# A change to a kernel

A Trainium2 kernel in raw Bass. Each change is traced through the code before it is run; then its result is given, and at the end why.

## The inputs

From the reference program:

~~~python
D_MODEL = 1024
BATCH = 1
SEQ = 256
DEPTH = 2
EPS = 1e-6
NEG_INF = -1e30
FORCE_SCORE = 1e9
HEAD_DIM = 64
ATT_SCALE = HEAD_DIM ** -0.5
NSA_HEADS = 8
NSA_KV_GROUPS = 2
NSA_HPG = NSA_HEADS // NSA_KV_GROUPS
CMP_LEN = 32
CMP_STRIDE = 16
CMP_HIDDEN = 2 * HEAD_DIM
SEL_LEN = 64
SEL_TOPN = 16
WINDOW = 512
NSA_QBLOCK = 64
SB_HEADS = 8
SB_QBLOCK = 128
NSA_Q_W = NSA_HEADS * HEAD_DIM
NSA_KV_W = NSA_KV_GROUPS * HEAD_DIM
NSA_GATE_W = 3 * NSA_HEADS
SB_W = SB_HEADS * HEAD_DIM
ATT_SPLIT_W = [NSA_Q_W] + [NSA_KV_W] * 6 + [NSA_GATE_W] + [SB_W] * 3
ATT_IN_W = sum(ATT_SPLIT_W)
ATT_OUT_W = NSA_Q_W + SB_W
HGRN_EXPAND = 128
HGRN_HEADS = D_MODEL // HGRN_EXPAND
HGRN_DK = HGRN_EXPAND
HGRN_W = HGRN_HEADS * HGRN_DK
HGRN_DV = D_MODEL // HGRN_HEADS
HGRN_CHUNK = 64
REC_IN_W = 2 * HGRN_W + 2 * HGRN_HEADS * HGRN_DV
MOE_GROUPS = 4
MOE_EPG = 8
MOE_EXPERTS = MOE_GROUPS * MOE_EPG
MOE_TOPK = 2
MOE_FF = 256
N_ATT = (DEPTH + 1) // 2
N_REC = DEPTH // 2
~~~

The reference program's inputs, by name, type and shape:

~~~text
x: float32 [1, 256, 1024]
norm_mix: float32 [2, 1024]
norm_ffn: float32 [2, 1024]
att_w_in: float32 [1, 1024, 2840]
att_w_out: float32 [1, 1024, 1024]
cmp_pe_k: float32 [1, 32, 64]
cmp_w1_k: float32 [1, 2048, 128]
cmp_w2_k: float32 [1, 128, 64]
cmp_pe_v: float32 [1, 32, 64]
cmp_w1_v: float32 [1, 2048, 128]
cmp_w2_v: float32 [1, 128, 64]
rec_w_in: float32 [1, 1024, 4096]
rec_lb_logits: float32 [2, 1024]
rec_gnorm: float32 [1, 128]
rec_w_out: float32 [1, 1024, 1024]
moe_w_grp: float32 [2, 1024, 4]
moe_b_grp: float32 [2, 4]
moe_w_exp: float32 [2, 1024, 32]
moe_b_exp: float32 [2, 32]
moe_w_gate: float32 [2, 32, 1024, 256]
moe_w_up: float32 [2, 32, 1024, 256]
moe_w_down: float32 [2, 32, 256, 1024]
final_norm: float32 [1024]
~~~

## The kernel

This version passes the check below. Parts that the changes do not touch are left out, as marked.

~~~python
from contextlib import ExitStack
import concourse.bass as bass
from concourse import mybir
F32 = mybir.dt.float32
F32R = mybir.dt.float32r
I32 = mybir.dt.int32
ALU = mybir.AluOpType
ACT = mybir.ActivationFunctionType
AX = mybir.AxisListType
P = 128
T = 256
TT = T // P
D = 1024
KD = D // P
# ... lines 15 to 17 left out
DH = 64
# ... lines 19 to 27 left out
GR, EPG = 4, 8
NE = GR * EPG
# ... lines 30 to 33 left out
NQ = NE // QE
# ... lines 35 to 77 left out
class Chain:
    def __init__(self, eng, semaphore, base=0):
        self.eng, self.semaphore, self.base, self.n = eng, semaphore, base, 0
    def __call__(self, ins):
        self.n += 1
        ins.then_inc(self.semaphore, 1)
# ... lines 84 to 106 left out
def hybrid_trunk(nc, x, norm_mix, norm_ffn, att_w_in, att_w_out, cmp_pe_k, cmp_w1_k, cmp_w2_k, cmp_pe_v,
                 cmp_w1_v, cmp_w2_v, rec_w_in, rec_lb_logits, rec_gnorm, rec_w_out, moe_w_grp, moe_b_grp,
                 moe_w_exp, moe_b_exp, moe_w_gate, moe_w_up, moe_w_down, final_norm, out):
    ctx = ExitStack()
    with ctx:
        address = {}
        def sb(name, shape, dt=F32):
            address[name] = (nc.sbuf_base + 31) // 32 * 32
            return ctx.enter_context(nc.sbuf_tensor(name, shape, dt))
# ... lines 116 to 121 left out
        ring = sb("ring", [P, NU, UW])
        h = sb("h", [P, TT, D])
        xg = sb("xg", [P, TT, D])
        xT = sb("xT", [P, KD, T])
        xg_parts = xg[:, :, :].rearrange("p t (k j) -> p t k j", k=KD)
        gain = sb("gain", [P, D])
        ident = sb("ident", [P, P])
        ones = sb("ones", [P, P])
        earlier = sb("earlier", [P, P])
        iota_slot = sb("iota_slot", [P, CAP])
        rank = sb("rank", [P, NE])
        iota_i = sb("iota_i", [P, NE], I32)
        norm_sum = sb("norm_sum", [P, 2 * NL + 1, TT])
        norm_part = sb("norm_part", [P, 2, TT, 4])
# ... lines 136 to 143 stand in the diff
        member = sb("member", [P, TT, NE])
        slot_of = sb("slot_of", [P, TT, NE])
        share = sb("share", [P, TT, NE])
        weight = sb("weight", [P, 2, TT])
        passes_f = sb("passes_f", [P, PASS_MAX])
        passes = [sb(f"passes{l}", [1, 1], I32) for l in range(NL)]
        lb_rows = sb("lb_rows", [P, P])[:, :]
        gnorm = sb("gnorm", [P, RV])[:, :]
        arena_t = sb("arena", [P, 19600])
# ... lines 153 to 158 stand in the diff
        qT = a(4, T)
        kv2 = a(2, NSA_G + 1, T)
        ksw = a(2, T)
        vsw = a(TT, 280)
        scores_at = a.at
        scores = a(2, HPG, T)
        probsT = a(2, TT, 512)
        cp = a(TT, NSA_H, 32)
        pcT = a(NSA_G, T)
        w2 = a(2, DH)
        pe_rows = a(2, P)
        causal = a(2, P)
        cmp_bias = a(2)
        cmp_x = a(2, 2 * NC)
# ... lines 173 to 212 left out
        states = [xT[:, 0:4, :].rearrange("p k t -> p (k t)"), xT[:, 4:8, :].rearrange("p k t -> p (k t)"),
# ... lines 214 to 226 left out
        x_hi = rounded("x_hi", [P, KD, T], "xT")
# ... lines 228 to 242 left out
        mix_lo = rounded("mix_lo", [P, 8, T], "xT")
        def quarter_hi(r):
            return w_hi[:, r % 4 // 2, :, r % 2 * P:(r % 2 + 1) * P]
        def quarter_lo(base, r):
            return w_lo[:, RING_SLOT[base + r // 4], :, r % 4 * P:(r % 4 + 1) * P]
        def quarter(base, r):
            return ring[:, RING_SLOT[base + r // 4], :]\
                .rearrange("p (k n) -> p k n", k=KD)[:, :, r % 4 * P:(r % 4 + 1) * P]
        def half_parts(base, m):
            return w_hi[:, m % 2], w_lo[:, RING_SLOT[base + m // 2], :, m % 2 * 256:(m % 2 + 1) * 256]
        def split_low(eng, base, r, stage):
            eng.wait_ge(s["w_high"], HIGH_BEFORE[stage] + r + 1)
            on_dve = stage == "kv" or stage == "rec" and r % 2 == 0
            eng.tensor_tensor(quarter_lo(base, r), quarter(base, r), quarter_hi(r).bitcast(F32), ALU.subtract)\
                .then_inc(s["w_low_dve" if on_dve else "w_low_pool"], 1)
# ... lines 258 to 263 stand in the diff
        hid_t = a(FF)
        hid = a(FF)
        hidT = a(KF, P)
        a.at = tail + RH * T
        square_moe = a(D)
        moe_end = a.at
        gatheredT = xT[:, 0:4, :].rearrange("p k t -> p (k t)").rearrange("p (k c) -> p k c", k=KD)
        y_rows = xT[:, 4:8, :].rearrange("p k t -> p (k t)")
        block = ctx.enter_context(nc.Block())
        def arrival(u, n=0):
            return s[f"unit{RING_SLOT[u]}_loaded"], 32 * (RING_LOADS[u] + n)
        def load(sp, dst, parts, arrived):
            for i, (part, src) in enumerate(parts):
                sp.dma_start(part(dst), src).then_inc(arrived if i < 2 else s["cmp_w1_rest"], 16)
# ... lines 278 to 358 left out
            for t in range(TT):
                sp.wait_ge(s["xg_done"], 2 * 2 * NL + t + 1)
                sp.dma_start(out[0, t * P:(t + 1) * P, :], xg[:, t, :]).then_inc(s["out_done"], 16)
            sp.wait_ge(s["out_done"], 16 * TT)
        @block.gpsimd
        def _(pool):
            link = Chain(pool, s["pool_chain"])
            def gain_load(v):
                src = [norm_mix[0], norm_ffn[0], norm_mix[1], norm_ffn[1], final_norm][v]
                if v:
                    pool.wait_ge(s["xg_done"], TT * v)
                pool.dma_start(gain[:, :], src.partition_broadcast(P)).then_inc(s["gain_loaded"], 16)
            def route_load(l):
                if l:
# ... lines 373 to 384 stand in the diff
            pool.memset(eps_col[:, :], EPS).then_inc(s["eps_done"], 1)
            pool.memset(kv2[:, :, NSA_G, :], 0.0).then_inc(s["kv2_zero"], 1)
            link(pool.memset(causal[:, :, :], 0.0))
            link(pool.affine_select(out=causal[:, 1, :], in_=causal[:, 1, :], compare_op=ALU.is_ge, fill=NEG,
                                    base=0, pattern=[[-1, P]], channel_multiplier=1))
            link(pool.memset(cmask[:, :, :], 0.0))
            link(pool.memset(cvis[:, :, :], 1.0))
            for dst, fill in ((cmask, NEG), (cvis, 0.0)):
                link(pool.affine_select(out=dst[:, :, :], in_=dst[:, :, :], compare_op=ALU.is_ge, fill=fill,
                                        base=1 - CMP_LEN, pattern=[[P, TT], [-CMP_STRIDE, NC]],
                                        channel_multiplier=1))
            link(pool.memset(later_all[:, :], -1.0))
            link(pool.affine_select(out=later_own[:, :], in_=later_all[:, :], compare_op=ALU.is_ge, fill=0.0,
                                    base=0, pattern=[[-1, P]], channel_multiplier=1))
            link(pool.memset(cp[:, :, :, :], 0.0))
            link(pool.memset(hv4[:, :, :, :], 0.0))
            link(pool.memset(ones[:, :], 1.0))
            link(pool.affine_select(out=earlier[:, :], in_=ones[:, :], compare_op=ALU.is_gt, fill=0.0, base=0,
                                    pattern=[[1, P]], channel_multiplier=-1))
            link(pool.iota(iota_i[:, :], pattern=[[1, NE]], base=0, channel_multiplier=0))
            link(pool.tensor_copy(rank[:, :], iota_i[:, :]))
            link(pool.tensor_scalar(iota_slot[:, :], rank[:, 0:CAP], 1.0, None, ALU.add))
            link(pool.tensor_scalar(rank[:, :], rank[:, :], 1.0 / 64, None, ALU.mult))
            link(pool.memset(before_query, 0.0))
# ... lines 409 to 414 stand in the diff
            for r in range(ATT_QUARTERS):
# ... lines 416 to 421 stand in the diff
            rlink(pool.memset(reset, 1.0))
            pool.memset(reset.rearrange("p (c i) -> p c i", i=CH)[:, :, 0:1], 0.0).then_inc(s["rec_const"], 1)
            route_load(1)
            def left(hh):
                sl = slice(4 * hh, 4 * hh + 4)
                cum = rB[:, sl, :].rearrange("p h (c i) -> p (h c) i", i=CH)
                pool.wait_ge(s["rec_cum"], hh + 1)
                pool.tensor_tensor(rD[:, sl, :].rearrange("p h (c i) -> p (h c) i", i=CH),
                                   cum[:, :, CH - 1:CH].broadcast_to([P, 4 * NCH, CH]), cum, ALU.subtract)\
                    .then_inc(s["rec_left"], 1)
            def k_out(hh):
                sl = slice(4 * hh, 4 * hh + 4)
                pool.wait_ge(s["rec_exps"], 4 * hh + 4)
                pool.tensor_tensor(rD[:, sl, :], rD[:, sl, :], rA[:, sl, :], ALU.mult)\
                    .then_inc(s["rec_kout"], 1)
            def k_in(hh):
                sl = slice(4 * hh, 4 * hh + 4)
# ... lines 439 to 450 left out
                    k_in((m - 8) // 2)
            gain_load(3)
            pool.wait_ge(s["rec_kout"], 2)
            pool.wait_ge(s["rec_kin"], 2)
            pool.wait_ge(s["w_low_pool"], LOW_POOL["mix1"])
            aMv = aM.rearrange("p h t -> p (h t)").rearrange("p (g t) -> p g t", t=P)
            pool.memset(aMv[0:CH, :, CH:P], 0.0).then_inc(s["rec_zero"], 1)
            pool.memset(aMv[CH:P, :, 0:CH], 0.0).then_inc(s["rec_zero"], 1)
            pool.wait_ge(s["rec_zero"], 2)
            for b in range(4):
                pool.wait_ge(s["rec_a_copied"], 2 * b + 2)
                v = aMv[:, 4 * b:4 * b + 4, :]
                pool.affine_select(out=v, in_=v, compare_op=ALU.is_ge, fill=0.0, base=0,
                                   pattern=[[0, 4], [1, P]], channel_multiplier=-1)\
# ... lines 465 to 472 stand in the diff
        @block.scalar
        def _(act):
            link = Chain(act, s["act_chain"])
            def norm(v, t, buf):
                if v == 0:
                    act.wait_ge(s[f"x_loaded{t}"], 16)
                    act.wait_ge(s["eps_done"], 1)
                else:
                    act.wait_ge(s["h_done"], H_NEEDED[v][t])
                link(act.activation(buf, h[:, t, :], ACT.Square, accum_out=norm_sum[:, v, t:t + 1]))
                rstd(v, t)
            def rstd(v, t):
                link(act.activation(norm_sum[:, v, t:t + 1], norm_sum[:, v, t:t + 1], ACT.Ln,
                                    bias=eps_col[:, 0:1], scale=1.0 / D))
                act.activation(norm_rstd[:, v, t:t + 1], norm_sum[:, v, t:t + 1], ACT.Exp, scale=-0.5)\
                    .then_inc(s["norm_rstd"], 1)
            def split_high(base, r, before=0):
                if r % 4 == 0:
                    act.wait_ge(*arrival(base + r // 4, before))
                act.activation(quarter_hi(r), quarter(base, r), ACT.Copy).then_inc(s["w_high"], 1)
            def split_mix(l, r, before):
                if r == 0:
                    act.wait_ge(*((s["rec_psum"], REC_QUARTERS) if l else (s["proj_psum"], 12)))
                if r >= 4:
                    act.wait_ge(s["mix_psum"], 8 * l + r // 2 * 2 - 2)
                split_high(BASE_REC + 8 if l else U_WO, r, before)
            def mix_and_norm(l, before):
                v = 2 * l + 1
                for m in range(4):
                    for r in (2 * m + 4, 2 * m + 5):
                        if r < MIX_QUARTERS:
                            split_mix(l, r, before)
                    for t in range(TT):
                        act.wait_ge(s["h_done"], 12 * l + 2 * m + t + 1)
                        link(act.activation(square_moe[:, 0:256], h[:, t, m * 256:(m + 1) * 256], ACT.Square,
                                            accum_out=norm_part[:, l, t, m:m + 1]))
                        if m == 3:
                            link(act.activation(square_moe[:, 0:4], norm_part[:, l, t, :], ACT.Copy,
                                                accum_out=norm_sum[:, v, t:t + 1]))
# ... lines 512 to 517 stand in the diff
                               bank(2 * t).rearrange("p (k t) -> p k t", k=4), ACT.Copy)\
                    .then_inc(s["xT_front"], 1)
            act.preload_act_table_set("natural_log_exp_and_others")
            act.dma_start(gain[:, :], norm_mix[0].partition_broadcast(P)).then_inc(s["gain_first"], 16)
            for i, pe in enumerate((cmp_pe_k, cmp_pe_v)):
                act.dma_start(pe_rows[0:LP, i, :], pe[0].rearrange("(j two) d -> j (two d)", two=2))\
                    .then_inc(s["cmp_small"], 16)
            for i, w in enumerate((cmp_w2_k, cmp_w2_v)):
                act.dma_start(w2[:, i, :], w[0]).then_inc(s["cmp_small"], 16)
            act.dma_start(lb_rows[0:2 * RH, :], rec_lb_logits.rearrange("l (h p) -> (l h) p", p=RK))\
                .then_inc(s["rec_small"], 16)
            act.dma_start(gnorm[:, :], rec_gnorm[0].partition_broadcast(P)).then_inc(s["rec_small"], 16)
            for t in range(TT):
                norm(0, t, square)
            for t in range(TT):
                xT_half(0, t)
            def proj(n):
                act.wait_ge(s["proj_psum"], n + 1)
                src = bank(n % 2)
                if n == 0:
                    act.activation(qT[:, 0:2, :], src.rearrange("p (a t) -> p a t", a=2), ACT.Copy,
                                   scale=DH ** -0.5).then_inc(s["proj_even"], 1)
                elif n == 2:
                    last = None
                    for kv in range(2):
                        for g in range(NSA_G):
                            part = bank(0)[g * DH:(g + 1) * DH, kv * T:(kv + 1) * T]
                            act.activation(kv2[0:DH, kv, g, :], part, ACT.Copy).then_inc(s["kv2_done"], 1)
                            last = act.activation(kv2[DH:P, kv, g, 0:T - 1], part[:, 1:T], ACT.Copy)
# ... lines 547 to 549 left out
                elif n == 4:
                    act.activation(vsw[:, 0, :], src[:, 0:280], ACT.Copy).then_inc(s["proj_even"], 1)
                elif n == 6:
                    act.activation(qbT[:, 0:2, :], src.rearrange("p (a t) -> p a t", a=2), ACT.Copy,
                                   scale=DH ** -0.5).then_inc(s["proj_even"], 1)
                elif n == 8:
                    act.activation(kbT[:, 0:2, :], src.rearrange("p (a t) -> p a t", a=2), ACT.Copy)\
                        .then_inc(s["proj_even"], 1)
                elif n == 10:
                    act.activation(vb[:, :, 0:256], src.rearrange("p (t n) -> p t n", t=TT), ACT.Copy)\
                        .then_inc(s["proj_even"], 1)
            def split_first(r):
                if r < 4:
                    if r == 0:
                        act.wait_ge(*arrival(U_Q))
                    act.activation(by_group(quarter_hi(r)), q_quarter(r), ACT.Copy).then_inc(s["w_high"], 1)
# ... lines 566 to 575 left out
            act.activation(wg_hi[:, :, :], wg, ACT.Copy).then_inc(s["w_high"], 1)
# ... lines 577 to 581 left out
            act.activation(kcT[0:DH, :], bank(5)[0:DH, 0:NC], ACT.Copy).then_inc(s["cmp_kv_done"], 1)
            act.activation(kcT[DH:P, :], bank(5)[0:DH, NC:2 * NC], ACT.Copy).then_inc(s["cmp_kv_done"], 1)
            act.activation(vc4, bank(5)[:, 64:192].rearrange("p (g d) -> p g d", g=2), ACT.Copy)\
# ... lines 585 to 603 left out
            for u in range(8):
# ... lines 605 to 613 left out
                if u == 0:
                    act.wait_ge(s["cmp_pT"], 1)
                    act.activation(pcT, bank(5).rearrange("p (g t) -> p g t", g=2), ACT.Copy)\
# ... lines 617 to 620 left out
                act.activation(probsT[:, u % 2, 0, :], bank(2), ACT.Copy).then_inc(s["nsa_pT_even"], 1)
# ... lines 622 to 631 left out
            for g in range(NSA_G):
                act.activation(mix_hi[:, 2 * g:2 * g + 2, :], bank(6 + g).rearrange("p (a t) -> p a t", a=2),
                               ACT.Copy).then_inc(s["oT_high"], 1)
# ... lines 635 to 643 left out
            def route(l):
                act.wait_ge(s["route_diff"], l + 1)
                for t in range(TT):
                    act.activation(route_t[:, 3, t, 0:GR], logit[:, t, 0:GR], ACT.Exp,
                                   bias=route_s[:, 0, t:t + 1], accum_out=route_s[:, 1, t:t + 1])\
                        .then_inc(s["route_exp"], 1)
                act.activation(route_s[:, 5, :], route_s[:, 4, :], ACT.Exp).then_inc(s["route_exp"], 1)
            def quad(l, n):
                act.wait_ge(s[f"gathered{l}"], 2 * n + 1)
                act.activation(gatheredT[:, 0:4, :], bank(0).rearrange("p (k c) -> p k c", k=4), ACT.Copy)\
# ... lines 654 to 661 left out
                act.activation(hidT, bank(4)[:, 0:FF].rearrange("p (j c) -> p j c", j=KF), ACT.Copy)\
                    .then_inc(s[f"hidT{l}"], 1)
                act.activation(shareT, bank(4)[:, FF:2 * FF].rearrange("p (t c) -> p t c", t=TT), ACT.Copy)\
                    .then_inc(s[f"shareT{l}"], 1)
                act.wait_ge(s[f"down{l}"], n + 1)
                act.activation(y_rows[:, 0:512], bank(5), ACT.Copy).then_inc(s[f"y_rows{l}"], 1)
            def experts(l):
                route(l)
# ... lines 670 to 690 left out
            for t in range(TT):
                split_rec(t)
                xT_half(2, t)
# ... lines 694 to 700 left out
            def log_f(hh):
                sl = slice(4 * hh, 4 * hh + 4)
# ... lines 703 to 705 left out
            def decay_exps(hh, first):
                sl = slice(4 * hh, 4 * hh + 4)
# ... lines 708 to 721 left out
            for m in range(16):
# ... lines 723 to 734 left out
                if 8 <= m < 12:
                    act.activation(rv[:, :, (m - 8) * 256:(m - 7) * 256],
                                   bank(m - 4).rearrange("p (t n) -> p t n", t=TT), ACT.Copy)\
# ... lines 738 to 744 left out
            for b in (0, 2):
                act.wait_ge(s["ko_psum"], b + 1)
                act.activation(koR[:, b // 2, (b % 2) * 512:(b % 2) * 512 + 512], bank(b), ACT.Copy)\
# ... lines 748 to 750 left out
            for b in range(4):
                act.wait_ge(s["a_psum"], b + 1)
                for lo in (0, CH):
                    act.activation(aMv[lo:lo + CH, 4 * b:4 * b + 4, lo:lo + CH],
                                   bank(4 + b)[lo:lo + CH, :].rearrange("p (g t) -> p g t", g=4)[:, :, lo:lo + CH],
                                   ACT.Copy).then_inc(s["rec_a_copied"], 1)
# ... lines 757 to 759 left out
            for t in range(TT):
                act.wait_ge(s["o_psum"], t + 1)
                o_ps = psum[:, 4 + 2 * t:6 + 2 * t, :].rearrange("p b n -> p (b n)")
                for hd in range(RH):
                    d = slice(hd * RV, (hd + 1) * RV)
# ... lines 765 to 771 left out
            for b in range(4):
                act.wait_ge(s["recT_psum"], b + 1)
                act.activation(mix_hi[:, 4 * (b % 2):4 * (b % 2) + 4, (b // 2) * P:(b // 2 + 1) * P],
                               bank(b).rearrange("p (k t) -> p k t", k=4), ACT.Copy).then_inc(s["recT_high"], 1)
# ... lines 776 to 780 left out
        def _(dve):
# ... lines 782 to 796 left out
            def xT_half(v, t):
                dve.wait_ge(s["xT_psum"], 4 * v + 2 * t + 2)
                dve.tensor_copy((x_hi if v in (0, 2) else xT)[:, 4:8, t * P:(t + 1) * P],
                                bank(2 * t + 1).rearrange("p (k t) -> p k t", k=4)).then_inc(s["xT_back"], 1)
            def x_low(v, t):
                dve.wait_ge(s["xT_front"], TT * v + t + 1)
                dve.wait_ge(s["xT_back"], TT * v + t + 1)
# ... lines 804 to 808 left out
            xT_half(0, 0)
            x_low(0, 0)
            xT_half(0, 1)
# ... lines 812 to 819 left out
            def proj(n):
# ... lines 821 to 823 left out
                if n in (1, 7):
                    dst = (qT if n == 1 else qbT)[:, 2:4, :]
                    ins = dve.tensor_scalar(dst, pair, DH ** -0.5, None, ALU.mult)
                elif n == 3:
                    ins = dve.tensor_copy(ksw, pair)
                elif n == 5:
                    ins = dve.tensor_copy(vsw[:, 1, :], src[:, 0:280])
                elif n == 9:
                    ins = dve.tensor_copy(kbT[:, 2:4, :], pair)
                else:
                    ins = dve.tensor_copy(vb[:, :, 256:512], src.rearrange("p (t n) -> p t n", t=TT))
                ins.then_inc(s["proj_odd"], 1)
# ... lines 836 to 849 left out
            for kv in range(2):
                link(dve.tensor_scalar(cmp_x[:, kv, :], hidden[:, kv, 0:NSA_G * NC],
                                       cmp_bias[:, kv:kv + 1], None, ALU.add))
            link(dve.tensor_tensor(cmp_g, cmp_x, cmp_x, ALU.mult))
            link(dve.tensor_scalar(cmp_g, cmp_g, GELU_B, 1.0, ALU.mult, ALU.add))
            dve.tensor_tensor(cmp_g, cmp_g, cmp_x, ALU.mult).then_inc(s["cmp_inner"], 1)
            dve.wait_ge(s["cmp_exp"], 1)
            link(dve.tensor_scalar(cmp_g, cmp_g, 1.0, None, ALU.add))
            link(dve.reciprocal(cmp_g, cmp_g))
            dve.wait_ge(s["const_done"], 1)
# ... lines 860 to 866 left out
            link(dve.tensor_scalar(gates, gates, 1.0, None, ALU.add))
            link(dve.reciprocal(gates, gates))
            dve.wait_ge(s["cmp_scores"], 1)
            for t in range(TT):
                for g in range(NSA_G):
                    c = t * HPG * NC
                    link(dve.tensor_tensor(cs[:, t, g * HPG:(g + 1) * HPG], bank(4 + g)[:, c:c + HPG * NC]
                                           .rearrange("p (h c) -> p h c", h=HPG),
                                           spread(cmask[:, t, :], 1, HPG), ALU.add))
# ... lines 876 to 879 left out
            def mask(u):
# ... lines 881 to 891 left out
                dve.tensor_tensor(v, src, m, ALU.add).then_inc(s["nsa_masked"], 1)
# ... lines 893 to 906 left out
            link(dve.tensor_reduce(cstat[:, 1, :], flat, AX.X, ALU.add))
# ... lines 908 to 933 left out
            for hd in range(SB_H):
# ... lines 935 to 937 left out
                dve.scalar_tensor_tensor(out=zt[:, hd % 3, :], in0=bank(SB_BANKS[hd % 4])[:, 0:384], scalar=0.0,
                                         in1=ztmp[:, hd % 3, :], op0=ALU.max, op1=ALU.add)\
                    .then_inc(s["sb_t"], 1)
                if hd in (2, 3):
                    g = hd - 2
                    dve.wait_ge(s["oT_high"], g + 1)
                    dve.wait_ge(s["proj_psum"], 12)
                    out_low(2 * g, 6 + g)
                if hd == 6:
                    sb_out(0)
            sb_out(1)
            def add_mix(l, banks):
                v = 2 * l + 1
                for m in range(4):
                    for t in range(TT):
                        c = slice(m * 256, (m + 1) * 256)
                        dve.wait_ge(s["mix_psum"], 8 * l + 2 * m + t + 1)
                        dve.tensor_tensor(h[:, t, c], bank(banks[m % 2 * 2 + t])[:, 0:256],
# ... lines 956 to 971 stand in the diff
                link(dve.tensor_tensor(t0[:, :, 0:GR], lg, spread(route_s[:, 0, :], 2, GR), ALU.add))
                link(dve.scalar_tensor_tensor(out=t0[:, :, 0:GR], in0=t0[:, :, 0:GR], scalar=0.0,
                                              in1=spread(rank[:, 0:GR], 1, TT), op0=ALU.is_lt, op1=ALU.add))
                link(dve.tensor_reduce(route_s[:, 2, :], t0[:, :, 0:GR], AX.X, ALU.min))
                link(dve.tensor_tensor(t1[:, :, 0:GR], spread(rank[:, 0:GR], 1, TT),
                                       spread(route_s[:, 2, :], 2, GR), ALU.not_equal))
                for t in range(TT):
                    link(dve.scalar_tensor_tensor(out=t0[:, t, :].rearrange("p (g e) -> p g e", g=GR),
                                                  in0=spread(t1[:, t, 0:GR], 2, EPG), scalar=NEG,
                                                  in1=le[:, t, :].rearrange("p (g e) -> p g e", g=GR),
                                                  op0=ALU.mult, op1=ALU.add))
                for k in range(2):
                    link(dve.tensor_reduce(route_s[:, 6 + k, :], t0, AX.X, ALU.max))
                    link(dve.tensor_tensor(t1, t0, spread(route_s[:, 6 + k, :], 2, NE), ALU.is_lt))
                    link(dve.tensor_tensor(t1, t1, spread(rank[:, :], 1, TT), ALU.add))
                    link(dve.tensor_reduce(route_s[:, 3, :], t1, AX.X, ALU.min))
                    link(dve.tensor_tensor(chosen[:, k], spread(rank[:, :], 1, TT),
                                           spread(route_s[:, 3, :], 2, NE), ALU.is_equal))
                    if k == 0:
                        link(dve.scalar_tensor_tensor(out=t0, in0=chosen[:, 0], scalar=3.0 * NEG, in1=t0,
                                                      op0=ALU.mult, op1=ALU.add))
                dve.tensor_tensor(route_s[:, 4, :], route_s[:, 7, :], route_s[:, 6, :], ALU.subtract)\
                    .then_inc(s["route_diff"], 1)
                dve.tensor_tensor(member[:, :, :], chosen[:, 0], chosen[:, 1], ALU.add)\
                    .then_inc(s["member_done"], 1)
                dve.wait_ge(s["route_exp"], 3 * (l + 1))
                link(dve.tensor_scalar(route_s[:, 10, :], route_s[:, 5, :], 1.0, None, ALU.add))
                link(dve.tensor_tensor(route_s[:, 11, :], route_s[:, 10, :], route_s[:, 1, :], ALU.mult))
                link(dve.reciprocal(weight[:, 0, :], route_s[:, 11, :]))
                link(dve.tensor_tensor(weight[:, 1, :], weight[:, 0, :], route_s[:, 5, :], ALU.mult))
                dve.wait_ge(s["slot_psum"], l + 1)
                dve.wait_ge(s["member_done"], l + 1)
                link(dve.scalar_tensor_tensor(out=slot_of[:, :, :],
                                              in0=bank(6)[:, 0:TT * NE].rearrange("p (t e) -> p t e", t=TT),
                                              scalar=1.0, in1=member[:, :, :], op0=ALU.add, op1=ALU.mult))
            def shares_and_rounds(l):
                link(dve.tensor_tensor(route_t[:, 1], chosen[:, 0], spread(weight[:, 0, :], 2, NE), ALU.mult))
                link(dve.tensor_tensor(share[:, :, :], chosen[:, 1], spread(weight[:, 1, :], 2, NE), ALU.mult))
                link(dve.tensor_tensor(share[:, :, :], share[:, :, :], route_t[:, 1], ALU.add))
                dve.wait_ge(s["total_psum"], l + 1)
                link(dve.tensor_reduce(route_s[:, 8, 0:1], bank(7)[:, 0:NE], AX.X, ALU.max))
# ... lines 1013 to 1015 left out
                link(dve.tensor_reduce(route_s[:, 9, 0:1], passes_f[:, 0:PASS_MAX - 1], AX.X, ALU.add))
# ... lines 1017 to 1021 left out
            def add_rows(l, m, done, first=False):
                if not first:
                    dve.wait_ge(s[f"added{l}"], 4 * m)
                for i, b in enumerate(COMBINE_BANKS):
# ... lines 1026 to 1028 left out
                    dve.tensor_tensor(v, bank(b), v, ALU.add).then_inc(done, 1)
            def quad(l, n, q):
                first = isinstance(n, int) and n == 0
                dve.tensor_tensor(slots, iota_slot[:, :].unsqueeze(1).unsqueeze(1).broadcast_to([P, TT, QE, CAP]),
                                  expert_columns(slot_of, q), ALU.is_equal).then_inc(s[f"slots{l}"], 1)
# ... lines 1034 to 1038 left out
                dve.wait_ge(s[f"slots{l}"], n + 1)
                dve.tensor_tensor(slots_share, slots, expert_columns(share, q), ALU.mult)\
# ... lines 1041 to 1049 left out
            def experts(l):
                route(l)
# ... lines 1052 to 1057 left out
                with dve.If(more > 0):
                    with dve.Fori(0, more) as r:
                        dve.tensor_scalar(slot_of[:, :, :], slot_of[:, :, :], -float(CAP), None, ALU.add)\
# ... lines 1061 to 1067 left out
                if l == 0:
                    xT_half(2, 0)
                    split_low(dve, BASE_REC, 0, "rec")
                    xT_half(2, 1)
# ... lines 1072 to 1082 left out
            link(dve.tensor_tensor(lbt[:, 2, :], lbt[:, 0, :], lbt[:, 1, :], ALU.add))
            link(dve.reciprocal(lbt[:, 3, :], lbt[:, 2, :]))
            link(dve.tensor_tensor(lbt[:, 0, :], lbt[:, 0, :], lbt[:, 3, :], ALU.mult))
            def key(m):
                v = rA[:, 2 * m:2 * m + 2, :]
                dve.wait_ge(s["rec_f"], m + 1)
                link(dve.tensor_scalar(v, v, 1.0, None, ALU.add))
# ... lines 1090 to 1092 left out
            def cumulate(hh):
                sl = slice(4 * hh, 4 * hh + 4)
                flat_cum = rB[:, sl, :].rearrange("p h t -> p (h t)")
                dve.wait_ge(s["rec_logf"], hh + 1)
                dve.tensor_tensor_scan(flat_cum, reset, rC[:, sl, :].rearrange("p h t -> p (h t)"), 0.0,
                                       ALU.mult, ALU.add).then_inc(s["rec_cum"], 1)
# ... lines 1099 to 1103 left out
            def queries(hh):
                sl = slice(4 * hh, 4 * hh + 4)
# ... lines 1106 to 1140 left out
            for c in range(NCH - 1):
# ... lines 1142 to 1145 left out
                else:
                    for hd in range(RH):
                        d = slice(hd * RV, (hd + 1) * RV)
                        dve.scalar_tensor_tensor(out=states[c][:, d], in0=states[c - 1][:, d],
                                                 scalar=decay[:, hd, c:c + 1], in1=kv[:, d],
                                                 op0=ALU.mult, op1=ALU.add).then_inc(s["state_done"], 1)
                dve.wait_ge(s["state_done"], RH * (c + 1))
            dve.wait_ge(s["a_psum"], 4)
            for t in range(TT):
                dve.wait_ge(s["o_rstd"], t + 1)
                o_ps = psum[:, 4 + 2 * t:6 + 2 * t, :].rearrange("p b n -> p (b n)")
                for hd in range(RH):
                    d = slice(hd * RV, (hd + 1) * RV)
                    ins = dve.scalar_tensor_tensor(out=o_rows[:, t, d], in0=o_ps[:, d],
                                                   scalar=ostat[:, 1, t * RH + hd:t * RH + hd + 1],
                                                   in1=e_gate[:, t, d], op0=ALU.mult, op1=ALU.mult)
                    ins.then_inc(s["o_done"], 1)
            for b in range(4):
                dve.wait_ge(s["recT_high"], b + 1)
                part = (slice(None), slice(4 * (b % 2), 4 * (b % 2) + 4), slice(b // 2 * P, (b // 2 + 1) * P))
# ... lines 1166 to 1170 left out
        def _(pe):
# ... lines 1172 to 1174 left out
            def transposes(v, t):
                for half in range(2):
                    pe.wait_ge(s["xg_done"], TT * v + t + 1)
                    for k in range(4):
                        last = pe.transpose(bank(2 * t + half)[:, k * P:(k + 1) * P], xg_parts[:, t, 4 * half + k, :],
                                            ident[:, :])
                    last.then_inc(s["xT_psum"], 1)
            def keep_clock(n, b):
                for _ in range(n):
                    pe.matmul(bank(b)[:, 0:P], ident[:, :], ident[:, :], start=True, stop=True)
            pe.wait_ge(s["ident_done"], 1)
            keep_clock(START, 7)
            for t in range(TT):
                transposes(0, t)
            pe.wait_ge(s["xT_front"], 2)
            pe.wait_ge(s["xT_back"], 2)
            def w_cols(r, n):
                return r[:, 0:KD * n].rearrange("p (k n) -> p k n", k=KD)
            def tile_T(dst, lhs):
                for k in range(KD):
                    last = pe.matmul(dst, lhs(k), xT[:, k, :], start=(k == 0), stop=(k == KD - 1))
                return last
            def tile_rows(dst, t, rhs):
                for k in range(KD):
                    last = pe.matmul(dst, xT[:, k, t * P:(t + 1) * P], rhs(k), start=(k == 0), stop=(k == KD - 1))
                return last
# ... lines 1201 to 1254 left out
            for i in range(2):
                last = pe.transpose(bank(5)[:, i * LP:(i + 1) * LP], pe_rows[0:LP, i, :], ident[0:LP, 0:LP])
# ... lines 1257 to 1306 left out
            def nsa_T(u):
# ... lines 1308 to 1312 left out
                for kb in range(u // 4 + 1):
                    for i in range(HPG):
                        last = pe.transpose(bank(2 + kb)[:, i * P:(i + 1) * P],
                                            scores[:, u % 2, i, kb * P:(kb + 1) * P], ident[:, :])
# ... lines 1317 to 1331 left out
            for u in range(8):
# ... lines 1333 to 1350 left out
                if u == 0:
                    pe.wait_ge(s["cmp_p_done"], 2)
                    for g in range(NSA_G):
                        for t in range(TT):
                            last = pe.transpose(bank(5)[:, g * T + t * P:g * T + (t + 1) * P],
                                                cp[:, t, g * HPG:(g + 1) * HPG, :].rearrange("p h c -> p (h c)"),
                                                ident[:, :])
# ... lines 1358 to 1406 left out
                if hd >= 1:
                    sb_pv(hd - 1)
            sb_pv(SB_H - 1)
            def mix(l, base, banks, tile_ready=None):
                for m in range(4):
                    pe.wait_ge(s["w_low_pool"], LOW_POOL[f"mix{l}"] + 2 * m + 2)
                    high, low = half_parts(base, m)
                    for t in range(TT):
                        if m == 0 and tile_ready:
                            tile_ready(t)
                        if m >= 2:
                            pe.wait_ge(s["h_done"], 12 * l + 2 * (m - 2) + t + 1)
                        three(bank(banks[m % 2 * 2 + t])[:, 0:256], None,
                              lambda j: mix_hi[:, j, t * P:(t + 1) * P], lambda j: mix_lo[:, j, t * P:(t + 1) * P],
# ... lines 1421 to 1439 stand in the diff
                pe.matmul(bank(6)[:, 0:2 * NE], earlier[:, :], both, start=True, stop=True, skip_group_check=True)
                pe.matmul(bank(6)[:, NE:2 * NE], ones[:, :], member[:, 0, :], start=False, stop=True,
                          skip_group_check=True).then_inc(s["slot_psum"], 1)
                pe.matmul(bank(7)[:, 0:NE], ones[:, :], member[:, 0, :], start=True, stop=False)
                pe.matmul(bank(7)[:, 0:NE], ones[:, :], member[:, 1, :], start=False, stop=True)\
                    .then_inc(s["total_psum"], 1)
            def combine(l, m):
                pe.wait_ge(s[f"shareT{l}"], m + 1)
                pe.wait_ge(s[f"y_rows{l}"], 2 * m + 2)
                for i, b in enumerate(COMBINE_BANKS):
                    t, half = divmod(i, 2)
                    pe.matmul(bank(b), shareT[:, t, :], y_rows[:, half * 512:(half + 1) * 512],
                              start=True, stop=True).then_inc(s[f"combined{l}"], 1)
            def quad(l, n, before):
                static = isinstance(n, int)
                pe.wait_ge(s[f"slots{l}"], n + 1)
                if not static:
                    pe.wait_ge(s[f"added{l}"], 4 * n - 4)
                for k in range(KD):
                    for t in range(TT):
                        last = pe.matmul(bank(k // 4)[:, k % 4 * P:(k % 4 + 1) * P], xg_parts[:, t, k, :],
                                         slots[:, t].rearrange("p e c -> p (e c)"), start=(t == 0), stop=(t == TT - 1))
# ... lines 1462 to 1489 left out
                for t in range(TT):
                    pe.transpose(bank(4)[:, FF + t * P:FF + (t + 1) * P],
                                 slots_share[:, t].rearrange("p e c -> p (e c)"), ident[:, :])
                pe.wait_ge(s[f"hid{l}"], 2 * n + 2)
                for j in range(KF):
                    last = pe.transpose(bank(4)[:, j * P:(j + 1) * P], hid[:, j::KF], ident[:, :])
# ... lines 1496 to 1510 left out
            def experts(l, before):
                route(l)
# ... lines 1513 to 1523 left out
                if l == 0:
                    keep_clock(NORM, 3)
# ... lines 1526 to 1530 left out
            pe.transpose(bank(7)[:, 0:2 * RH], lb_rows[0:2 * RH, :], ident[0:2 * RH, 0:2 * RH])\
                .then_inc(s["lb_psum"], 1)
            pe.wait_ge(s["xT_front"], 6)
            pe.wait_ge(s["xT_back"], 6)
# ... lines 1535 to 1566 left out
            for b in range(4):
                t, half = b // 2, b % 2
                for i in range(4):
                    last = pe.transpose(bank(b)[:, i * P:(i + 1) * P], rD[:, 4 * half + i, t * P:(t + 1) * P],
                                        ident[:, :])
# ... lines 1572 to 1582 left out
            def state(c):
# ... lines 1584 to 1587 left out
                for hd in range(RH):
                    d = slice(hd * P, (hd + 1) * P)
# ... lines 1590 to 1597 left out
            for t in range(TT):
                pe.wait_ge(s["rec_a_masked"], 4)
                acc = psum[:, 4 + 2 * t:6 + 2 * t, :].rearrange("p b n -> p (b n)")
                for hd in range(RH):
                    d = slice(hd * P, (hd + 1) * P)
                    pe.matmul(acc[:, d], aMv[:, t * RH + hd, :], rv[:, t, d], start=(hd % 4 == 0), stop=True,
                              skip_group_check=True)
                for c in (2 * t, 2 * t + 1):
# ... lines 1606 to 1608 left out
                    for hd in range(RH):
                        d = slice(hd * P, (hd + 1) * P)
# ... lines 1611 to 1615 left out
            for b in range(4):
                t, half = b // 2, b % 2
                pe.wait_ge(s["o_done"], 4 * b + 4)
                for i in range(4):
                    d = (4 * half + i) * P
                    last = pe.transpose(bank(b)[:, i * P:(i + 1) * P], o_rows[:, t, d:d + P], ident[:, :])
# ... lines 1622 to 1625 left out
_INS = ["x", "norm_mix", "norm_ffn", "att_w_in", "att_w_out", "cmp_pe_k", "cmp_w1_k", "cmp_w2_k", "cmp_pe_v",
        "cmp_w1_v", "cmp_w2_v", "rec_w_in", "rec_lb_logits", "rec_gnorm", "rec_w_out", "moe_w_grp", "moe_b_grp",
        "moe_w_exp", "moe_b_exp", "moe_w_gate", "moe_w_up", "moe_w_down", "final_norm"]
# ... lines 1629 to 1641 left out
~~~

## The check

Each version is built for the chip and then run in the instruction-level simulator with its race detector on. The run must end, and the outputs must be finite and agree with the reference within bounds. A version can fail by a data race, a semaphore race, a deadlock, NaN or inf, wrong values, a read of memory that it has not written, or a refusal by the build. The simulator fills memory that was never written with NaN and refuses most reads of bytes that still belong to an earlier tile.

## Change 1, to the kernel above

~~~diff
--- before.py
+++ after.py
@@ -136,8 +136,8 @@
         norm_rstd = sb("norm_rstd", [P, 2 * NL + 1, TT])
         eps_col = sb("eps_col", [P, 1])
         w_route = sb("w_route", [P, KD, GR + NE])
-        b_route = sb("b_route", [P, GR + NE])
-        logit = sb("logit", [P, TT, GR + NE])
+        b_route = sb("b_route", [P, 1])
+        both_halves = sb("both_halves", [P, GR + NE])
         route_t = sb("route_t", [P, 4, TT, NE])
         route_s = sb("route_s", [P, 16, TT])
         chosen = sb("chosen", [P, 2, TT, NE])
@@ -153,6 +153,7 @@
         psum = ctx.enter_context(nc.psum_tensor("psum", [P, 8, 512], F32))
         def bank(b):
             return psum[:, b, :]
+        logit = bank(5)[:, 0:TT * (GR + NE)].rearrange("p (t n) -> p t n", t=TT)
         spare = arena_t[:, 0:SPARE * UW].rearrange("p (s w) -> p s w", s=SPARE)
         tail = SPARE * UW
         a = Arena(arena_t)
@@ -258,6 +259,7 @@
         a = Arena(arena_t)
         a.at = tail
         slots = a(TT, QE, CAP)
+        logit_rows = slots.rearrange("p t e c -> p (t e c)")
         slots_share = a(TT, QE, CAP)
         shareT = a(TT, P)
         egate = a(FF)
@@ -373,12 +375,16 @@
                     pool.wait_ge(s["route_used"], l)
                 pool.dma_start(w_route[:, :, 0:GR], moe_w_grp[l].rearrange("(p k) n -> p k n", k=KD))\
                     .then_inc(s["route_loaded"], 16)
-                pool.dma_start(w_route[:, :, GR:], moe_w_exp[l].rearrange("(p k) n -> p k n", k=KD))\
+                pool.dma_start(w_route[:, :, GR:GR + NE], moe_w_exp[l].rearrange("(p k) n -> p k n", k=KD))\
                     .then_inc(s["route_loaded"], 16)
-                pool.dma_start(b_route[:, 0:GR], moe_b_grp[l].partition_broadcast(P))\
+                pool.dma_start(b_route[0:GR, :], moe_b_grp[l].rearrange("(n one) -> n one", one=1))\
                     .then_inc(s["route_loaded"], 16)
-                pool.dma_start(b_route[:, GR:], moe_b_exp[l].partition_broadcast(P))\
+                pool.dma_start(b_route[GR:GR + NE, :], moe_b_exp[l].rearrange("(n one) -> n one", one=1))\
                     .then_inc(s["route_loaded"], 16)
+            def clear_rows(l):
+                pool.wait_ge(s["mix_psum"], 8 * l + 8)
+                for p in (32, 96):
+                    pool.memset(logit_rows[p:p + 32, :], 0.0).then_inc(s["rows_zero"], 1)
             link(pool.memset(ident[:, :], 0.0))
             pool.affine_select(out=ident[:, :], in_=ident[:, :], compare_op=ALU.not_equal, fill=1.0, base=0,
                                pattern=[[-1, P]], channel_multiplier=1).then_inc(s["ident_done"], 1)
@@ -409,6 +415,7 @@
             link(pool.affine_select(out=before_query, in_=before_query, compare_op=ALU.is_gt, fill=NEG, base=0,
                                     pattern=[[1, P]], channel_multiplier=-1))
             link(pool.tensor_copy(before_r[:, :], before_query))
+            link(pool.tensor_tensor(both_halves[:, :], ident[:, 0:GR + NE], ident[:, 64:64 + GR + NE], ALU.add))
             pool.tensor_copy(ident_r[:, :], ident[:, :]).then_inc(s["const_done"], 1)
             route_load(0)
             gain_load(1)
@@ -416,6 +423,7 @@
                 split_low(pool, U_QB, r, "att")
             for r in range(MIX_QUARTERS):
                 split_low(pool, U_WO, r, "mix0")
+            clear_rows(0)
             gain_load(2)
             rlink = Chain(pool, s["pool_rec_chain"])
             pool.wait_ge(s["xg_done"], 3 * TT)
@@ -465,8 +473,9 @@
                     .then_inc(s["rec_a_masked"], 1)
             for r in range(MIX_QUARTERS):
                 split_low(pool, BASE_REC + 8, r, "mix1")
+            clear_rows(1)
             gain_load(4)
-        START, ROUTE, NORM = 16, 18, 10
+        START, ROUTE, NORM = 16, 14, 10
         PROJ_AT = {0: 6, 2: 7, 3: 8, 4: 9, 5: 10, 6: 11}
         COMBINE_BANKS = (7, 2, 0, 1)
         H_NEEDED = [None, (7, 8), (10, 12), (19, 20), (22, 24)]
@@ -512,6 +521,10 @@
                             rstd(v, t)
                 for t in range(TT):
                     xT_half(v, t)
+                    act.wait_ge(s["rows_zero"], 2 * l + 2)
+                    act.wait_ge(s["route_psum"], TT * l + t + 1)
+                    act.activation(logit_rows[64:64 + GR + NE, t * P:(t + 1) * P],
+                                   bank(4 + 2 * t)[64:64 + GR + NE, 0:P], ACT.Copy).then_inc(s["route_rows"], 1)
             def xT_half(v, t):
                 act.wait_ge(s["xT_psum"], 4 * v + 2 * t + 1)
                 act.activation((x_hi if v in (0, 2) else xT)[:, 0:4, t * P:(t + 1) * P],
@@ -956,16 +969,17 @@
                                           h[:, t, c], ALU.add).then_inc(s["h_done"], 1)
                         if m == 3 and t == 0:
                             norm(v, 0)
+                xT_half(v, 0)
                 norm(v, 1)
+                xT_half(v, 1)
+            def route(l):
+                dve.wait_ge(s["route_loaded"], 64 * (l + 1))
+                dve.wait_ge(s["rows_zero"], 2 * l + 2)
                 for t in range(TT):
-                    xT_half(v, t)
-            def route(l):
-                dve.wait_ge(s["route_psum"], l + 1)
-                dve.wait_ge(s["route_loaded"], 64 * (l + 1))
-                for t in range(TT):
-                    ins = dve.tensor_tensor(logit[:, t, :], bank(4 + t)[:, 0:GR + NE], b_route[:, :], ALU.add)
-                    ins.then_inc(s["route_logit"], 1)
-                dve.wait_ge(s["route_logit"], TT * (l + 1))
+                    dve.wait_ge(s["route_psum"], TT * l + t + 1)
+                    dve.tensor_scalar(logit_rows[0:GR + NE, t * P:(t + 1) * P], bank(4 + 2 * t)[0:GR + NE, 0:P],
+                                      b_route[0:GR + NE, 0:1], None, ALU.add).then_inc(s["route_rows"], 1)
+                dve.wait_ge(s["route_logit"], l + 1)
                 lg, le = logit[:, :, 0:GR], logit[:, :, GR:]
                 t0, t1 = route_t[:, 0], route_t[:, 1]
                 link(dve.tensor_reduce(route_s[:, 0, :], lg, AX.X, ALU.max, negate=True))
@@ -1421,19 +1435,26 @@
                               lambda j: high[:, j, :], lambda j: low[:, j, :], True).then_inc(s["mix_psum"], 1)
                     if m % 2:
                         free_units(1)
+                pe.wait_ge(s["route_loaded"], 64 * (l + 1))
                 for t in range(TT):
                     transposes(2 * l + 1, t)
+                    pe.wait_ge(s["xT_front"], TT * (2 * l + 1) + t + 1)
+                    pe.wait_ge(s["xT_back"], TT * (2 * l + 1) + t + 1)
+                    for k in range(KD):
+                        last = pe.matmul(bank(4 + 2 * t)[k % 2 * 64:k % 2 * 64 + GR + NE, 0:P], w_route[:, k, :],
+                                         xT[:, k, t * P:(t + 1) * P], start=(k < 2), stop=(k >= KD - 2))
+                    last.then_inc(s["route_psum"], 1)
             pe.wait_ge(s["oT_high"], 2)
             pe.wait_ge(s["oT_low"], 4)
             pe.wait_ge(s["sb_a"], SB_H)
             mix(0, U_WO, (0, 1, 4, 5))
             def route(l):
-                pe.wait_ge(s["route_loaded"], 64 * (l + 1))
+                pe.wait_ge(s["route_rows"], 2 * TT * (l + 1))
+                pe.wait_ge(s["const_done"], 1)
                 for t in range(TT):
-                    pe.wait_ge(s["xT_front"], TT * (2 * l + 1) + t + 1)
-                    pe.wait_ge(s["xT_back"], TT * (2 * l + 1) + t + 1)
-                    last = tile_rows(bank(4 + t)[:, 0:GR + NE], t, lambda k: w_route[:, k, :])
-                last.then_inc(s["route_psum"], 1)
+                    last = pe.matmul(logit[:, t, :], logit_rows[:, t * P:(t + 1) * P], both_halves[:, :],
+                                     start=True, stop=True)
+                last.then_inc(s["route_logit"], 1)
                 keep_clock(ROUTE, 3)
                 pe.wait_ge(s["member_done"], l + 1)
                 both = member[:, :, :].rearrange("p t e -> p (t e)")
~~~

### Trace

1. Inventory, in diff order.
 - Buffers: `b_route` becomes [P,1], the SBUF `logit` goes, and `both_halves` [P,36] is new.
 - `logit` is now a view of PSUM bank 5, columns 0..71.
 - `logit_rows` is a flat view of `slots`, at `tail` in the arena.
 - Pool: bias loads go to one column over partitions 0..3 and 4..35. `clear_rows(l)` is new, with semaphore `rows_zero`. `both_halves` is built from `ident`. `clear_rows` is called after each mix split. `ROUTE` goes from 18 to 14.
 - ACT: after each `xT_half(v, t)`, it copies bank 4+2t rows 64..99 into `logit_rows`, incrementing `route_rows`.
 - DVE: `xT_half(v, 0)` moves before `norm(v, 1)`. `route` adds the bias on rows 0..35 and waits for `route_logit`.
 - PE: router matmuls move into `mix`, with outputs in banks 4 and 6. `route` sums the halves into bank 5.

2. Arithmetic. For k = 0, 2, 4, 6 the output is rows 0..35; for k = 1, 3, 5, 7 it is rows 64..99, since `k % 2 * 64` is the start. Column p of `both_halves` is 1 at rows p and 64+p for p < 36. Thus `logit[token, n]` is row n plus row 64+n, and the bias is in row n only, so it is counted once. The bias DMA puts group values on rows 0..3 and expert values on 4..35, the column order of `w_route`. The sources were broadcast as rows of 4 and 32, so `"(n one) -> n one"` gives [4,1] and [32,1].

3. Do the interleaved accumulations spoil each other? `start=(k < 2)` clears at k=0 and at k=1, both in bank 4+2t. The Trainium skill's PSUM page says clearing covers the bank over the written 32-partition quadrants: 36 rows from 0 cover quadrants 0 and 1, and 36 rows from 64 cover quadrants 2 and 3. The sets are disjoint, so k=2..7 accumulate properly. Start partition 64 is a legal column tile for 36 columns. No `skip_group_check` is passed; whether the group check separates partitions is not printed, and the two groups share no partition.

4. Are all 128 rows of `logit_rows` finite before the contraction? `clear_rows` writes rows 32..63 and 96..127, all columns. DVE writes 0..35 and ACT 64..99. Union: 0..127. Width: the `slots` tile viewed as "(e c)" serves as a 128-column operand, so TT of them give 256 columns, and `t * P:(t + 1) * P` stays inside. Rows 32..35 and 96..99 are written twice, and both later writers wait for `rows_zero` at `2 * l + 2`: 2 in layer 0, 4 in layer 1. Pool adds exactly two per call. No NaN can meet a zero of `both_halves`.

5. Can the memset overwrite live arena data? It waits for `mix_psum` 8 (16 in layer 1), the last mix matmul. Attention or recurrence products feed that mix before it completes. The concurrent ACT scratch is `square_moe`, at `tail + RH * T`, which is `tail` + 2048 elements, while the rows occupy `tail`..`tail` + 255. The expert stage's own writes to `slots` follow `route_logit`, incremented by the last matmul that reads the rows. The arena's other aliases lie partly in omitted lines; none of the printed accesses is still open.

6. Can the DVE reorder block? Layer 0: DVE adds m=3 for t=0, runs `norm(1, 0)`, adds t=1, then waits for `xT_psum` 6. PE reaches `transposes(1, 0)` after all mix matmuls and needs `xg_done` 3, already issued by `norm(1, 0)`. ACT has done its two `rstd` calls after `h_done` 7 and 8, both before its first `xT_half`. `xT_front` 3 and `xT_back` 3 follow, PE does the router for t=0, and `route_psum` is 1. ACT copies rows and waits for `xT_psum` 7. DVE `norm(1, 1)` gives `xg_done` 4 and PE transposes t=1. No cycle. Layer 1 uses `xT_front` 7 and 8 and `route_psum` 3 and 4.

7. Pool order: `clear_rows(0)` waits for the mix after every `split_low` for it is issued, and after `route_load(0)` and `gain_load(1)`. `clear_rows(1)` also follows all mix1 splits, and `gain_load(3)` came earlier. PE's new `route_loaded` wait is 64 then 128. The second load needs `route_used` 1 from layer 0, whose increment is in omitted lines. No wait closes on itself.

8. Bank reuse. Layer 0's mix uses banks 0, 1, 4, 5. Router t=0 writes bank 4 after `xT_back` 3, which DVE issues after its last m=3 add, so even the m=3, t=1 result is consumed. That covers layer 1 too, whatever its bank list. Bank 6 is read by `oT_high` and `out_low` before `oT_low` 4. `keep_clock(ROUTE, 3)` follows the `xT_back` wait for t=1, so bank 3 has been read.

9. Do ACT and DVE collide in bank 4 or 6? Both may read after `route_psum`: DVE partitions 0..35, ACT 64..99. That is quadrants 0, 1 against 2, 3. The Trainium skill's PSUM page reports that different quadrants of one bank run clean between engines. PE writes those banks next only after `route_rows` 4 (or 8).

10. Bank 5 as `logit`. PE writes it after `route_rows` reaches four per layer, two from each engine, so no subset satisfies the wait. DVE reads it up to the expert masking step. ACT reads it for Exp only after `route_diff`, beyond the last printed DVE read. PE's next writes are bank 3, then 6 and 7 after `member_done`. Expert use of bank 5 depends on `gatheredT`, which ACT produces after its `route` in a strict FIFO queue. Each DVE instruction has at most one PSUM tensor input: `lg` with `route_s`, or `le` with `t1`.

11. `both_halves` on Pool: `ident` was selected many chained instructions earlier, and each core reads only partitions it wrote itself, columns 0..35 and 64..99. `const_done` comes after the chained add, and PE waits for it in `route`. The tail of `Chain.__call__` is omitted, but Pool instructions queue in order and `const_done` is on the next one over the same partitions.

12. `xT` aliases `mix_lo`. ACT and DVE write `xT` only after `xT_psum`, on transposes PE issued after the last mix matmul; matmuls complete in program order. `gatheredT` and `y_rows` also alias it, but come after the router has read `xT`. SBUF shrinks: 288 + 144 bytes out, 4 + 144 in.

13. Names `rows_zero` and `route_rows` are new, and the making of `s` is in omitted lines, which the diff does not alter. If names had to be listed, the build would stop. The verdict cannot rest on that. Renamed counts (`route_logit` to l+1, `route_psum` to TT per layer) agree at every printed wait.

14. Weighing: no printed line gives a fault. The riskiest access is the full 128-row read of `logit_rows`; it is closed by the two 32-row memsets with `rows_zero`, together with `pe.wait_ge(s["route_rows"], 2 * TT * (l + 1))`. Next is the paired read of one bank, closed by quadrant separation. The residue is the group check and the unseen semaphore table. The forecast is a pass.

Verdict before the run: it passes the check (chance of passing: 82 in 100).

### Result

The version passed the check. It also gave the right result on a Trainium2 chip.

## Why change 1 passed

A near version failed with a data race:

~~~text
PsumBankConflict: PSUM bank conflict (core 0): PE WRITE(psum) and the earlier DVE READ(psum) both use PSUM bank 4, partitions 0-31, and nothing orders them: the earlier instruction is DVE instruction #118 and engine PE is only synchronized with DVE instructions through #117.
[cut]
~~~

From that version to this one (the hunks that bear on the fault; 5 others are left out):

~~~diff
--- before.py
+++ after.py
@@ -381,4 +382,8 @@
                 pool.dma_start(b_route[GR:GR + NE, :], moe_b_exp[l].rearrange("(n one) -> n one", one=1))\
                     .then_inc(s["route_loaded"], 16)
+            def clear_rows(l):
+                pool.wait_ge(s["mix_psum"], 8 * l + 8)
+                for p in (32, 96):
+                    pool.memset(logit_rows[p:p + 32, :], 0.0).then_inc(s["rows_zero"], 1)
             link(pool.memset(ident[:, :], 0.0))
             pool.affine_select(out=ident[:, :], in_=ident[:, :], compare_op=ALU.not_equal, fill=1.0, base=0,
@@ -514,7 +522,8 @@
                 for t in range(TT):
                     xT_half(v, t)
+                    act.wait_ge(s["rows_zero"], 2 * l + 2)
                     act.wait_ge(s["route_psum"], TT * l + t + 1)
                     act.activation(logit_rows[64:64 + GR + NE, t * P:(t + 1) * P],
-                                   bank(4)[64:64 + GR + NE, t * P:(t + 1) * P], ACT.Copy).then_inc(s["route_rows"], 1)
+                                   bank(4 + 2 * t)[64:64 + GR + NE, 0:P], ACT.Copy).then_inc(s["route_rows"], 1)
             def xT_half(v, t):
                 act.wait_ge(s["xT_psum"], 4 * v + 2 * t + 1)
@@ -966,7 +975,8 @@
             def route(l):
                 dve.wait_ge(s["route_loaded"], 64 * (l + 1))
+                dve.wait_ge(s["rows_zero"], 2 * l + 2)
                 for t in range(TT):
                     dve.wait_ge(s["route_psum"], TT * l + t + 1)
-                    dve.tensor_scalar(logit_rows[0:GR + NE, t * P:(t + 1) * P], bank(4)[0:GR + NE, t * P:(t + 1) * P],
+                    dve.tensor_scalar(logit_rows[0:GR + NE, t * P:(t + 1) * P], bank(4 + 2 * t)[0:GR + NE, 0:P],
                                       b_route[0:GR + NE, 0:1], None, ALU.add).then_inc(s["route_rows"], 1)
                 dve.wait_ge(s["route_logit"], l + 1)
@@ -1432,5 +1442,5 @@
                     pe.wait_ge(s["xT_back"], TT * (2 * l + 1) + t + 1)
                     for k in range(KD):
-                        last = pe.matmul(bank(4)[k % 2 * 64:k % 2 * 64 + GR + NE, t * P:(t + 1) * P], w_route[:, k, :],
+                        last = pe.matmul(bank(4 + 2 * t)[k % 2 * 64:k % 2 * 64 + GR + NE, 0:P], w_route[:, k, :],
                                          xT[:, k, t * P:(t + 1) * P], start=(k < 2), stop=(k >= KD - 2))
                     last.then_inc(s["route_psum"], 1)
@@ -1441,9 +1451,8 @@
             def route(l):
                 pe.wait_ge(s["route_rows"], 2 * TT * (l + 1))
+                pe.wait_ge(s["const_done"], 1)
                 for t in range(TT):
-                    for i in range(2):
-                        p = slice(64 * i, 64 * i + GR + NE)
-                        last = pe.matmul(logit[:, t, :], logit_rows[p, t * P:(t + 1) * P], ident[p, p],
-                                         start=(i == 0), stop=(i == 1))
+                    last = pe.matmul(logit[:, t, :], logit_rows[:, t * P:(t + 1) * P], both_halves[:, :],
+                                     start=True, stop=True)
                 last.then_inc(s["route_logit"], 1)
                 keep_clock(ROUTE, 3)
~~~

The easiest place to break is the router output of the second tile. PE's t=1 matmuls wait for `xT_back`, which DVE increments in `xT_half(v, 1)`. DVE's read of the t=0 logits comes after that, in `route`. So nothing orders that read before PE's t=1 write; `route_rows` orders only the later matmuls.

The near version wrote both tiles to `bank(4)`, at columns `t * P:(t + 1) * P`. Its message gives a PE write and a DVE read of bank 4, partitions 0-31, with PE synchronized only through #117. Likely #117 is the back half of `xT_half(v, 1)` and #118 the t=0 `tensor_scalar`; the message does not name the lines. Disjoint columns do not help: the Trainium skill's PSUM page says engines collide by bank and quadrant, and the message applies that.

Here `bank(4 + 2 * t)` puts t=1 in bank 6. ACT needs no such help, since its t=0 copy precedes its own `xT_half(v, 1)`, for which PE waits. DVE and ACT may share a bank because rows 0..35 and 64..99 lie in different quadrants.

The near run does not test the new 128-row sum; the code closes it, with memsets of rows 32..63 and 96..127 ordered by `rows_zero`.

The trace in hindsight. The forecast was right. Steps 8 and 9 decided it: bank 4 is free after `xT_back` 3, bank 6 takes t=1, and PE returns to either only after `route_rows`. The trace never asked why two banks are needed: step 14 ranked the 128-row read first and the paired DVE and ACT read next, and did not list PE's t=1 write against DVE's t=0 read. The pass settles two doubts it left open: the group check accepts the interleaved groups of step 3, and the semaphore names of step 13 exist. Steps 5, 7, 11 and 13 rested partly on left-out lines.

To carry over. When a matmul stage is pipelined by tile, check whether the wait before the next tile's PSUM write also covers the other engine's read of the previous tile; if not, the two tiles need a wait that does cover it or different banks (or quadrants), not merely different columns.
